# A change to a kernel

A Trainium2 kernel in Tile for eight cores. Each change is traced through the code before it is run; then its result is given, and at the end why.

## The reference

~~~python
import jax, jax.numpy as jnp
from jax import lax
import numpy as np
D_MODEL = 1024
BATCH = 1
SEQ = 2048
DEPTH = 1
CHUNK = 64
HEAD_DIM = 64
N_HEADS_SB = 4
N_HEADS_CH = 8
CONV_CH = 256
CONV_WIDTH = 3
N_PREV_CHUNKS = 8
BAND = (N_PREV_CHUNKS + 1) * CHUNK
REL_CLIP = 128
Q_BLOCK = 128
D_SB = N_HEADS_SB * HEAD_DIM
D_CH = N_HEADS_CH * HEAD_DIM
D_MIX = D_SB + D_CH + CONV_CH
D_IN = 3 * D_SB + 3 * D_CH + 3 * CONV_CH
N_OUT_GROUPS = D_MIX // HEAD_DIM
D_FF = ((8 * D_MODEL // 3 + 255) // 256) * 256
EPS = 1e-6
kernel_name = "hybrid_stickbreak_chunkattn_shortconv_block"
def rmsnorm(x, w):
    xf = x.astype(jnp.float32)
    y = xf * lax.rsqrt(jnp.mean(xf * xf, axis=-1, keepdims=True) + EPS)
    return (y * w.astype(jnp.float32)).astype(x.dtype)
def group_rmsnorm(y, w):
    b, s, _ = y.shape
    yg = y.astype(jnp.float32).reshape(b, s, N_OUT_GROUPS, HEAD_DIM)
    yg = yg * lax.rsqrt(jnp.mean(yg * yg, axis=-1, keepdims=True) + EPS)
    return (yg.reshape(b, s, D_MIX) * w.astype(jnp.float32)).astype(y.dtype)
def to_heads(t):
    b, s, _ = t.shape
    return t.reshape(b, s, -1, HEAD_DIM).transpose(0, 2, 1, 3)
def from_heads(t):
    b, h, s, d = t.shape
    return t.transpose(0, 2, 1, 3).reshape(b, s, h * d)
def stick_breaking_attention(q, k, v):
    b, h, s, d = q.shape
    n = s // Q_BLOCK
    qb = (q.astype(jnp.float32) * (d ** -0.5)).reshape(b, h, n, Q_BLOCK, d)
    kb = k.astype(jnp.float32).reshape(b, h, n, Q_BLOCK, d)
    vb = v.astype(jnp.float32).reshape(b, h, n, Q_BLOCK, d)
    idx = jnp.arange(Q_BLOCK)
    after_mat = (idx[:, None] > idx[None, :]).astype(jnp.float32)
    diag_mask = idx[None, :] < idx[:, None]
    out = jnp.zeros((b, h, n, Q_BLOCK, d), jnp.float32)
    carry = jnp.zeros((b, h, n, Q_BLOCK), jnp.float32)
    for o in range(n):
        z = jnp.einsum('bhnqd,bhnkd->bhnqk', qb[:, :, o:], kb[:, :, :n - o])
        log_rest = jax.nn.log_sigmoid(-z)
        if o == 0:
            log_rest = jnp.where(diag_mask, log_rest, 0.0)
        after = jnp.einsum('bhnqj,js->bhnqs', log_rest, after_mat) + carry[:, :, o:, :, None]
        w = jnp.exp(jax.nn.log_sigmoid(z) + after)
        if o == 0:
            w = jnp.where(diag_mask, w, 0.0)
        out = out.at[:, :, o:].add(jnp.einsum('bhnqk,bhnkd->bhnqd', w, vb[:, :, :n - o]))
        carry = carry.at[:, :, o:].add(jnp.sum(log_rest, axis=-1))
    return out.reshape(b, h, s, d).astype(v.dtype)
def chunked_relpos_attention(q, k, v, rel_bias):
    b, h, s, d = q.shape
    nc = s // CHUNK
    pad = N_PREV_CHUNKS * CHUNK
    qc = (q.astype(jnp.float32) * (d ** -0.5)).reshape(b, h, nc, CHUNK, d)
    kpad = jnp.pad(k, ((0, 0), (0, 0), (pad, 0), (0, 0))).reshape(b, h, nc + N_PREV_CHUNKS, CHUNK, d)
    vpad = jnp.pad(v, ((0, 0), (0, 0), (pad, 0), (0, 0))).reshape(b, h, nc + N_PREV_CHUNKS, CHUNK, d)
    band_idx = jnp.arange(nc)[:, None] + jnp.arange(N_PREV_CHUNKS + 1)[None, :]
    kb = kpad[:, :, band_idx].reshape(b, h, nc, BAND, d).astype(jnp.float32)
    vb = vpad[:, :, band_idx].reshape(b, h, nc, BAND, d).astype(jnp.float32)
    scores = jnp.einsum('bhcqd,bhckd->bhcqk', qc, kb)
    p = jnp.arange(CHUNK)[:, None]
    m = jnp.arange(BAND)[None, :]
    rel = jnp.clip(N_PREV_CHUNKS * CHUNK + p - m, -REL_CLIP, REL_CLIP) + REL_CLIP
    bias = rel_bias.astype(jnp.float32)[:, rel]
    valid = jnp.repeat(band_idx >= N_PREV_CHUNKS, CHUNK, axis=1)
    scores = jnp.where(valid[None, None, :, None, :], scores + bias[None, :, None], -jnp.inf)
    probs = jax.nn.softmax(scores, axis=-1)
    out = jnp.einsum('bhcqk,bhckd->bhcqd', probs, vb)
    return out.reshape(b, h, s, d).astype(v.dtype)
def short_conv_mixer(gate_b, gate_c, xc, conv_w):
    hc = gate_c * xc
    y = lax.conv_general_dilated(
        hc, conv_w[:, None, :].astype(hc.dtype), window_strides=(1,),
        padding=[(CONV_WIDTH - 1, 0)], dimension_numbers=('NWC', 'WIO', 'NWC'),
        feature_group_count=CONV_CH)
    return gate_b * y
def swiglu(x, w_gate, w_up, w_down):
    return (jax.nn.silu(x @ w_gate) * (x @ w_up)) @ w_down
def setup_float32(seed: int = 0) -> dict:
    key = jax.random.key(0)
    ks = jax.random.split(key, 14)
    f32 = jnp.float32
    def gain(k, n):
        return 1.0 + 0.02 * jax.random.normal(k, (DEPTH, n), f32)
    return {
        "x": jax.random.normal(ks[0], (BATCH, SEQ, D_MODEL), f32),
        "attn_norm_w": gain(ks[1], D_MODEL),
        "w_in": jax.random.normal(ks[2], (DEPTH, D_MODEL, D_IN), f32) * D_MODEL ** -0.5,
        "q_norm_w": gain(ks[3], HEAD_DIM),
        "k_norm_w": gain(ks[4], HEAD_DIM),
        "rel_bias": 0.1 * jax.random.normal(ks[5], (DEPTH, N_HEADS_CH, 2 * REL_CLIP + 1), f32),
        "conv_w": jax.random.normal(ks[6], (DEPTH, CONV_WIDTH, CONV_CH), f32) * CONV_WIDTH ** -0.5,
        "out_norm_w": gain(ks[7], D_MIX),
        "w_out": jax.random.normal(ks[8], (DEPTH, D_MIX, D_MODEL), f32) * D_MIX ** -0.5,
        "ffn_norm_w": gain(ks[9], D_MODEL),
        "w_gate": jax.random.normal(ks[10], (DEPTH, D_MODEL, D_FF), f32) * D_MODEL ** -0.5,
        "w_up": jax.random.normal(ks[11], (DEPTH, D_MODEL, D_FF), f32) * D_MODEL ** -0.5,
        "w_down": jax.random.normal(ks[12], (DEPTH, D_FF, D_MODEL), f32) * D_FF ** -0.5,
    }
def reference_float32(x, attn_norm_w, w_in, q_norm_w, k_norm_w, rel_bias, conv_w, out_norm_w,
              w_out, ffn_norm_w, w_gate, w_up, w_down):
    widths = [D_SB] * 3 + [D_CH] * 3 + [CONV_CH] * 3
    split_points = [int(v) for v in np.cumsum(widths)[:-1]]
    for l in range(DEPTH):
        h = rmsnorm(x, attn_norm_w[l])
        proj = h @ w_in[l]
        (q_a, k_a, v_a, q_b, k_b, v_b, g_b, g_c, x_c) = jnp.split(proj, split_points, axis=-1)
        y_sb = from_heads(stick_breaking_attention(to_heads(q_a), to_heads(k_a), to_heads(v_a)))
        qh = rmsnorm(to_heads(q_b), q_norm_w[l])
        kh = rmsnorm(to_heads(k_b), k_norm_w[l])
        y_ch = from_heads(chunked_relpos_attention(qh, kh, to_heads(v_b), rel_bias[l]))
        y_cv = short_conv_mixer(g_b, g_c, x_c, conv_w[l])
        y = group_rmsnorm(jnp.concatenate([y_sb, y_ch, y_cv], axis=-1), out_norm_w[l])
        x = x + y @ w_out[l]
        x = x + swiglu(rmsnorm(x, ffn_norm_w[l]), w_gate[l], w_up[l], w_down[l])
    return x
_drawn_inputs = setup_float32
def setup_float32(seed=0):
    import zlib
    import numpy as np
    out = dict(_drawn_inputs(seed))
    spreads = {}
    factors = {'q_norm_w': 4.525,
     'k_norm_w': 5.723,
     'out_norm_w': 3.726,
     'ffn_norm_w': 5.106,
     'rel_bias': 3.528}
    for name, (base, spread) in spreads.items():
        noise = np.random.default_rng([zlib.crc32(name.encode()), seed]).standard_normal(out[name].shape)
        drawn = base * np.exp(spread * noise) if base else spread * noise
        out[name] = __import__('jax').numpy.asarray(drawn.astype(out[name].dtype))
    for name, factor in factors.items():
        out[name] = (out[name] * factor).astype(out[name].dtype)
    return out
def setup_inputs():
    return {k: jnp.asarray(v).astype(jnp.bfloat16) for k, v in setup_float32(0).items()}
def reference(**inputs):
    out = reference_float32(**{k: v.astype(jnp.float32) for k, v in inputs.items()})
    return jax.tree.map(lambda v: v.astype(jnp.bfloat16), out)
~~~

## The kernel

This version passes the check below.

~~~python
from contextlib import ExitStack
import numpy as np
import concourse.bass as bass
import concourse.tile as tile
from concourse import mybir
from concourse.kernels.custom_comms.operand import get_peer_info
from concourse.libnrt import TRN2_NUM_CORES_PER_NODE, ArmIdentity
ARMS = [ArmIdentity(k, n=TRN2_NUM_CORES_PER_NODE) for k in range(TRN2_NUM_CORES_PER_NODE)]
AT = {a.logical: a.pa for a in ARMS}
BF = mybir.dt.bfloat16
FP = mybir.dt.float32
HF = mybir.dt.float16
AF = mybir.ActivationFunctionType
OP = mybir.AluOpType
AX = mybir.AxisListType
EPS = 1e-6
GROUPS = [list(range(8))]
NEG = -30000.0
def input_shard_spec():
    chip = ("core_a", "core_b", "hbm")
    return {"rel_bias": (None, chip, None), "x": (None, chip, None)}
def kernel(tc, ins, outs):
    nc = tc.nc
    out = outs[0]
    def dep(after, before):
        tc.add_manual_dep(
            after.ins, before.ins.name,
            mybir.DependencyInfo(mybir.DependencyClass.NoSync, mybir.DependencyReason.DATA),
            reason="order",
        )
    state = {"load": None, "phase": []}
    def act_phase(name):
        ld = nc.scalar.preload_act_table_set(name)
        for i in state["phase"]:
            dep(ld, i)
        state["load"] = ld
        state["phase"] = [ld]
    def act(*a, **k):
        i = nc.scalar.activation(*a, **k)
        dep(i, state["load"])
        state["phase"].append(i)
        return i
    with (
        tc.sbuf_pool(name="const", bufs=1) as cp,
        tc.sbuf_pool(name="wts", bufs=1) as wp,
        tc.sbuf_pool(name="act", bufs=1) as ap,
        tc.sbuf_pool(name="work", bufs=2) as kp,
        tc.tile_pool(name="dram", bufs=1, space=bass.MemoryType.DRAM) as dp,
        tc.psum_pool(name="ps", bufs=1) as pp,
        tc.manual_schedule(engines={mybir.EngineType.PE, mybir.EngineType.Activation, mybir.EngineType.DVE}),
    ):
        g = nc.gpsimd
        v = nc.vector
        mm = nc.tensor.matmul
        KQ, V0, VW = 384, 384, 132
        HAL = KQ + 2 * VW
        MSG = HAL + 4
        def et(name, dt=FP):
            return pp.tile([128, 512 if dt == FP else 1024], dt, name=name, tag="e", bufs=6)
        def ot(name):
            return pp.tile([128, 512], FP, name=name, tag="o", bufs=2)
        def rows(a):
            return a.rearrange("(r p) -> r p", p=128)
        onw = ins["out_norm_w"]
        prm0 = cp.tile([8, 128], BF, name="prm0")
        prq = cp.tile([1, 128], BF, name="prq")
        prm = cp.tile([32, 128], BF, name="prm")
        prh = cp.tile([1, 128], BF, name="prh")
        rbrow = cp.tile([1, 384], BF, name="rbrow")
        rbt = cp.tile([1, 384], BF, name="rbt")
        ident = cp.tile([128, 128], BF, name="ident")
        identh = cp.tile([128, 128], HF, name="identh")
        zer = cp.tile([128, 512], BF, name="zer")
        g.memset(ident[:], 0.0)
        g.affine_select(out=ident[:], in_=ident[:], pattern=[[-1, 128]], compare_op=OP.not_equal, fill=1.0, base=0, channel_multiplier=1)
        v.memset(zer[:], 0.0)
        v.memset(prm[:], 0.0)
        v.memset(rbt[:], 0.0)
        act_phase("natural_log_exp_and_others")
        nc.scalar.dma_start(out=prq[:, 0:64], in_=ins["q_norm_w"][0:1, :])
        nc.scalar.dma_start(out=prq[:, 64:128], in_=ins["k_norm_w"][0:1, :])
        nc.scalar.dma_start(out=rbrow[0:1, 0:257], in_=ins["rel_bias"][0, 0:1, :])
        x = ins["x"]
        xr = ap.tile([128, 2, 1024], BF, name="xr")
        for t in range(2):
            nc.sync.dma_start(out=xr[:, t, :], in_=x[0, t * 128:(t + 1) * 128, :])
        nc.sync.dma_start(out=prm0[:], in_=rows(ins["attn_norm_w"][0, :]))
        pidg = g.partition_id()
        table = np.zeros((8, 128, 16), np.float32)
        for c in range(8):
            if c < 7:
                table[c, :, 8 + c + 1] = 1.0
            table[c, :, 1] = float(c % 2)
            table[c, :, 2] = 1.0 - float(c % 2)
            table[c, :, 3] = float((c // 2) % 2)
            table[c, :, 4] = 1.0 - float((c // 2) % 2)
            for i in range(2):
                table[c, 64 + 2 * c + i, 5 + i] = -1.0
                table[c, 96 + 2 * c + i, 5 + i] = -1.0
        tab = nc.inline_tensor(table, name="core_table")
        ct = cp.tile([128, 16], FP, name="ct")
        v.tensor_copy(out=identh[:], in_=ident[:])
        g.dma_start(out=ct[:], in_=tab[bass.ds(pidg, 1), :, :].rearrange("c p n -> (c p) n"))
        w_in = ins["w_in"][0].rearrange("(k p) n -> p k n", p=128)
        wi = {}
        def w8(shape, name):
            return wp.tile(shape, BF, name=name, tag="w8", bufs=9)
        def ldw(*parts):
            t = w8([128, 8, 512], "wi")
            o = 0
            for a, n in parts:
                nc.sync.dma_start(out=t[:, :, o:o + n], in_=w_in[:, :, a:a + n])
                for q in range(0, n, 64):
                    wi[a + q] = (t, o + q)
                o += n
        def wcol(k, c0, n):
            t, o = wi[c0]
            return t[:, k, o:o + n]
        ldw((0, 512))
        ldw((768, 256), (1280, 256))
        ldw((1024, 256), (1536, 256))
        ldw((1792, 512))
        ldw((512, 256), (2304, 256))
        ldw((2560, 512))
        anti = cp.tile([128, 128], BF, name="anti")
        blk = cp.tile([128, 128], BF, name="blk")
        wm65 = cp.tile([65, 128], BF, name="wm65")
        negT = cp.tile([128, 128], HF, name="negT")
        dmask = kp.tile([128, 128], FP, name="dmask", tag="b2", bufs=4)
        farm = cp.tile([128, 64], BF, name="farm")
        fark = cp.tile([128, 64], BF, name="fark")
        cw = cp.tile([128, 144], HF, name="cw")
        H = cp.tile([128, 256], BF, name="H")
        def sel(t, base, pat, cm, cmp, fill):
            g.affine_select(out=t[:], in_=t[:], pattern=pat, compare_op=cmp, fill=fill, base=base, channel_multiplier=cm)
        g.memset(anti[:], 0.0)
        sel(anti, -127, [[1, 128]], 1, OP.not_equal, 1.0)
        g.memset(negT[:], -1.0)
        sel(negT, 0, [[-1, 128]], 1, OP.is_ge, 0.0)
        g.memset(dmask[:], 1.0)
        sel(dmask, 0, [[1, 128]], -1, OP.is_gt, 0.0)
        srcA = ap.tile([128, 8, MSG], HF, name="srcA", tag="t8a", bufs=1)
        recvA = ap.tile([128, 8, MSG], HF, name="recvA", tag="t11", bufs=1)
        qa = ap.tile([128, 2048], HF, name="qa")
        ka = ap.tile([128, 2048], HF, name="ka")
        mp = ap.tile([128, 16, 65], BF, name="mp")
        mx = cp.tile([128, 16], FP, name="mx")
        mxd = cp.tile([128, 16], FP, name="mxd")
        g.memset(mp[:], 0.0)
        g.memset(wm65[0:64, :], 1.0 / 64)
        g.memset(wm65[64:65, :], EPS)
        g.memset(farm[0:64, :], 0.0)
        g.memset(farm[64:128, :], NEG)
        g.memset(fark[0:64, :], NEG)
        g.memset(fark[64:128, :], 0.0)
        g.memset(cw[:], 0.0)
        g.memset(cw[:, 64:80], 1.0)
        g.memset(cw[:, 96:112], 1.0)
        g.memset(qa[64:128, :], 0.0)
        g.memset(ka[64:128, :], 0.0)
        g.memset(ka[64:65, :], 1.0)
        g.dma_start(out=prm[8:16, :], in_=rows(ins["ffn_norm_w"][0, :]))
        g.dma_start(out=prm[16:24, :], in_=rows(onw[0, :]))
        g.dma_start(out=prm[24:30, :], in_=ins["conv_w"][0].rearrange("w (r p) -> (w r) p", p=128))
        g.dma_start(out=prh[0:1, 0:64], in_=onw[0:1, bass.ds(pidg * 64 + 256, 64)])
        g.dma_start(out=prh[0:1, 64:128], in_=onw[0:1, bass.ds((pidg // 2) * 64, 64)])
        cols = cp.tile([128, 40], FP, name="cols")
        nw = cp.tile([128, 8], FP, name="nw")
        pw = et("pw")
        def warm(n, cnt=512):
            for _ in range(n):
                mm(pw[:, 0:cnt], lhsT=zer[:, 0:128], rhs=zer[:, 0:cnt], start=True, stop=True)
        warm(9)
        xT = ap.tile([128, 8, 256], HF, name="xT", tag="t4a", bufs=1)
        def rms_sq(src, n, d, tag):
            junk = kp.tile([128, 1024], BF, name="junk", tag="b2", bufs=4)
            st = kp.tile([128, 4], FP, name="st" + tag, bufs=4)
            h = d // 2
            v.tensor_tensor_reduce(out=junk[0:n, h:d], in0=src[:, h:d], in1=src[:, h:d], scale=1.0 / d, scalar=EPS,
                                   op0=OP.mult, op1=OP.add, accum_out=st[0:n, 3:4])
            return st, junk
        def rms_rows(src, n, d, st, junk):
            h = d // 2
            act(junk[0:n, 0:h], src[:, 0:h], AF.Square, accum_out=st[0:n, 0:1])
            act(st[0:n, 1:2], st[0:n, 0:1], AF.Ln, bias=st[0:n, 3:4], scale=1.0 / d)
            act(st[0:n, 2:3], st[0:n, 1:2], AF.Exp, scale=-0.5)
            return st[0:n, 2:3]
        def bcol(c0, n, m):
            return cols[:, c0:c0 + n].unsqueeze(2).to_broadcast([128, n, m])
        xss = []
        pt = et("pt", BF)
        nc.tensor.transpose(pt[:, 0:8], prm0[:, :], ident[0:8, 0:8])
        sqx = [rms_sq(xr[:, t, :], 128, 1024, "x") for t in range(2)]
        for t in range(2):
            r = rms_rows(xr[:, t, :], 128, 1024, *sqx[t])
            xs = kp.tile([128, 1024], HF, name="xs", tag="b2", bufs=4)
            v.tensor_scalar(out=xs[:], in0=xr[:, t, :], scalar1=r, scalar2=None, op0=OP.mult)
            xss.append(xs)
            if t == 0:
                v.tensor_copy(out=nw[:], in_=pt[:, 0:8])
        for t in range(2):
            px = et("px", HF)
            for k in range(8):
                nc.tensor.transpose(px[:, k * 128:(k + 1) * 128], xss[t][:, k * 128:(k + 1) * 128], identh[:])
            warm(3)
            nk = 5
            v.tensor_tensor(out=xT[:, 0:nk, t * 128:(t + 1) * 128], in0=px[:, 0:nk * 128].rearrange("p (k n) -> p k n", k=nk),
                            in1=nw[:, 0:nk].unsqueeze(2).to_broadcast([128, nk, 128]), op=OP.mult)
            for k in range(nk, 8):
                act(xT[:, k, t * 128:(t + 1) * 128], px[:, k * 128:(k + 1) * 128], AF.Copy, scale=nw[:, k:k + 1])
        def mm2(po_, lo, c0, c1):
            for k in range(8):
                for half_, cc_ in ((0, c0), (1, c1)):
                    mm(po_[half_ * 64:half_ * 64 + 64, lo:lo + 256], lhsT=wcol(k, cc_, 64), rhs=xT[:, k, 0:256], start=(k == 0), stop=(k == 7))
        def mm1(po_, lo, c0):
            for k in range(8):
                mm(po_[:, lo:lo + 256], lhsT=wcol(k, c0, 128), rhs=xT[:, k, 0:256], start=(k == 0), stop=(k == 7))
        v.memset(blk[:], 0.0)
        v.memset(blk[0:64, 0:64], 1.0 / 64)
        v.memset(blk[64:128, 64:128], 1.0 / 64)
        v.memset(mx[:], 3.0e38)
        v.memset(srcA[64:128, :, 256:384], 0.0)
        for t in range(2):
            v.memset(srcA[:, :, V0 + t * VW + 64:V0 + t * VW + 65], 1.0)
            v.memset(srcA[:, :, V0 + t * VW + 129:V0 + t * VW + 132], 0.0)
        sA5 = srcA[0:64].rearrange("p (i e u) c -> p i e u c", i=2, e=2)
        pk = et("pk")
        for i in range(2):
            mm1(pk, i * 256, 256 + 128 * i)
        for e in range(2):
            act(sA5[:, :, e, 0, 0:256], pk[e * 64:e * 64 + 64].rearrange("p (i c) -> p i c", i=2), AF.Copy)
        v.tensor_copy(out=sA5[:, :, :, 1, 0:256].rearrange("p i e c -> p (i e) c"), in_=sA5[:, :, :, 0, 0:256].rearrange("p i e c -> p (i e) c"))
        pq = et("pq")
        for i in range(2):
            mm1(pq, i * 256, 128 * i)
        for e in range(2):
            dst = sA5[:, :, e, :, 256:384]
            src = pq[e * 64:e * 64 + 64].rearrange("p (i u c) -> p i u c", i=2, u=2)
            if e == 0:
                v.tensor_scalar(out=dst, in0=src, scalar1=0.125, scalar2=None, op0=OP.mult)
            else:
                act(dst, src, AF.Copy, scale=0.125)
        v.tensor_copy(out=srcA[64:128, :, 0:256].rearrange("p s (i c) -> p s i c", i=2),
                      in_=ct[64:128, 5:7].unsqueeze(1).unsqueeze(3).to_broadcast([64, 8, 2, 128]))
        def exchange(recv, src, acquire=None):
            with tc.collective(replica_groups=GROUPS, shared_outs=[recv], sems=1) as cc:
                inc = cc.remote_dma_broadcast_einops(recv, src, remote_sem=cc.sems[0], rearrange="R p S c -> S p R c")
                cc.wait_inc(cc.sems[0], inc, acquire=[recv])
        exchange(recvA[:, :, 0:KQ], srcA[:, :, 0:KQ])
        srcB = ap.tile([128, 8, 256], HF, name="srcB", tag="t4b", bufs=1)
        recvB = ap.tile([128, 8, 256], HF, name="recvB")
        pend = []
        def qk_norm():
            pb_, sq_, p_ = pend.pop(0)
            pm = et("pm")
            mm(pm[:], lhsT=blk[:], rhs=sq_[:], start=True, stop=True)
            rs = kp.tile([128, 512], FP, name="rs", tag="rs", bufs=2)
            act(rs[:], pm[:], AF.Ln, bias=EPS)
            act(rs[:], rs[:], AF.Exp, scale=-0.5)
            v.scalar_tensor_tensor(out=srcB[:, p_ * 2:p_ * 2 + 2, :].rearrange("p s c -> p (s c)"), in0=pb_[:],
                                   scalar=wqk[:, 0:1], in1=rs[:], op0=OP.mult, op1=OP.mult)
        for piece in range(4):
            pb = et("pb")
            for s in range(2):
                S = piece * 2 + s
                mm2(pb, s * 256, 768 + 64 * S, 1280 + 64 * S)
            sq = kp.tile([128, 512], BF, name="sq", tag="P", bufs=5)
            act(sq[:], pb[:], AF.Square)
            if piece == 0:
                ptq = et("ptq", BF)
                nc.tensor.transpose(ptq[:, 0:1], prq[:, :], ident[0:1, 0:1])
                wqk = cp.tile([128, 1], FP, name="wqk")
                v.tensor_scalar(out=wqk[0:64, :], in0=ptq[0:64, 0:1], scalar1=0.125, scalar2=None, op0=OP.mult)
                v.tensor_copy(out=wqk[64:128, :], in_=ptq[64:128, 0:1])
            if pend:
                qk_norm()
            pend.append((pb, sq, piece))
            if piece == 1:
                rbc = cp.tile([1, 1], FP, name="rbc")
                v.tensor_copy(out=rbc[:], in_=rbrow[0:1, 256:257])
                v.tensor_scalar(out=rbt[0:1, 0:257], in0=rbrow[0:1, 0:257], scalar1=rbc[:, 0:1], scalar2=None, op0=OP.subtract)
                rbd = dp.tile([1, 384], BF, name="rbd")
                nc.sync.dma_start(out=rbd[:], in_=rbt[:])
                rbv = rbd[:]
                nc.sync.dma_start(out=H[:], in_=bass.AP(rbv.tensor, rbv.offset + 1, [[1, 128], [1, 256]]))
        vt = [srcA[:, :, V0 + t * VW:V0 + (t + 1) * VW] for t in range(2)]
        pvc = []
        for t in range(2):
            pc_ = et("pvc")
            for k in range(8):
                mm(pc_[:], lhsT=xT[:, k, t * 128:(t + 1) * 128], rhs=wcol(k, 1792, 512), start=(k == 0), stop=(k == 7))
            pvc.append(pc_)
            if t == 0:
                qk_norm()
                exchange(recvB[:], srcB[:])
                act_phase("softplus")
                Me = cp.tile([128, 128], HF, name="Me")
                Mo = cp.tile([128, 128], HF, name="Mo")
                Ne = cp.tile([128, 128], BF, name="Ne")
                No = cp.tile([128, 128], BF, name="No")
                v.tensor_scalar(out=Me[:], in0=dmask[:], scalar1=ct[:, 2:3], scalar2=ct[:, 1:2], op0=OP.mult, op1=OP.add)
                v.tensor_scalar(out=Mo[:], in0=dmask[:], scalar1=ct[:, 1:2], scalar2=None, op0=OP.mult)
                v.tensor_scalar(out=Ne[:], in0=Me[:], scalar1=1.0, scalar2=-NEG, op0=OP.subtract, op1=OP.mult)
                v.tensor_scalar(out=No[:], in0=Mo[:], scalar1=1.0, scalar2=-NEG, op0=OP.subtract, op1=OP.mult)
                MM, NM = (Me, Mo), (Ne, No)
            v.tensor_copy(out=vt[t][:, :, 0:64], in_=pc_[:].rearrange("p (s d) -> p s d", s=8))
        sbs = ExitStack()
        sbp = sbs.enter_context(tc.sbuf_pool(name="sb", bufs=1))
        pC = [ot("pC") for b in range(2)]
        for b in range(2):
            mm(pC[b][:], lhsT=zer[:, 0:128], rhs=zer[:], start=True, stop=False)
        def kA(kb):
            return recvA[:, kb // 2, (kb % 2) * 128:(kb % 2) * 128 + 128]
        def qA(lo_j, hi_j):
            return recvA[:, lo_j:hi_j, 256:384]
        sp = {}
        cpend = []
        def carry():
            kb, lo_j, hi_j = cpend.pop(0)
            b = lo_j // 4
            mm(pC[b][:, (lo_j - 4 * b) * 128:(hi_j - 4 * b) * 128], lhsT=cw[:, 16 - kb:144 - kb], rhs=sp[kb][:, (lo_j - kb // 2) * 128:(hi_j - kb // 2) * 128],
               start=False, stop=(kb == 0))
        def sb1(kb, lo_j, hi_j):
            j0 = kb // 2
            n = (hi_j - lo_j) * 128
            pz = et("pz")
            mm(pz[:, 0:n], lhsT=kA(kb), rhs=qA(lo_j, hi_j), start=True, stop=True)
            if kb not in sp:
                sp[kb] = sbp.tile([128, (8 - j0) * 128], HF, name=f"sp{kb}")
            o = (lo_j - j0) * 128
            act(sp[kb][:, o:o + n], pz[:, 0:n], AF.Softplus)
            if lo_j == j0:
                g.tensor_tensor(out=sp[kb][:, 0:128], in0=sp[kb][:, 0:128], in1=MM[kb % 2][:], op=OP.mult)
            cpend.append((kb, lo_j, hi_j))
            if len(cpend) > 4:
                carry()
        pieces = []
        for kb in range(15, -1, -1):
            j0 = kb // 2
            if j0 < 4:
                pieces += [(kb, 4, 8), (kb, j0, 4)]
            else:
                pieces += [(kb, j0, 8)]
        def sbn(n):
            for _ in range(n):
                if pieces:
                    sb1(*pieces.pop(0))
        sbn(2)
        for t in range(2):
            pvs = et("pvs")
            for k in range(8):
                mm(pvs[:, 0:256], lhsT=xT[:, k, t * 128:(t + 1) * 128], rhs=wcol(k, 512, 256), start=(k == 0), stop=(k == 7))
            v.tensor_copy(out=vt[t][:, :, 65:129].rearrange("p (h u) d -> p h u d", u=2),
                          in_=pvs[:, 0:256].rearrange("p (h d) -> p h d", h=4).unsqueeze(2).to_broadcast([128, 4, 2, 64]))
            sbn(2)
        pth = et("pth", BF)
        nc.tensor.transpose(pth[:, 0:1], prh[:, :], ident[0:1, 0:1])
        ptc = et("ptc", BF)
        nc.tensor.transpose(ptc[:, 0:32], prm[:, :], ident[0:32, 0:32])
        v.tensor_copy(out=cols[:, 0:31], in_=ptc[:, 0:31])
        v.tensor_copy(out=cols[:, 31:32], in_=pth[:, 0:1])
        v.tensor_tensor(out=cols[0:64, 32:33], in0=cols[0:64, 31:32], in1=ct[0:64, 2:3], op=OP.mult)
        v.tensor_tensor(out=cols[0:64, 33:34], in0=cols[0:64, 31:32], in1=ct[0:64, 1:2], op=OP.mult)
        v.tensor_tensor(out=cols[64:128, 34:35], in0=cols[64:128, 31:32], in1=ct[64:128, 4:5], op=OP.mult)
        v.tensor_tensor(out=cols[64:128, 35:36], in0=cols[64:128, 31:32], in1=ct[64:128, 3:4], op=OP.mult)
        yc = ap.tile([128, 2, 256], BF, name="yc")
        sqc = kp.tile([128, 512], BF, name="sqc", tag="sqc", bufs=1)
        ycf = kp.tile([128, 512], FP, name="ycf", tag="ycf", bufs=1)
        hcs = {}
        def conv1(c):
            pg, px_ = et("pg"), et("pxc")
            for p_, c0 in ((pg, 2560), (px_, 2816)):
                for k in range(8):
                    mm(p_[:, 0:256], lhsT=wcol(k, c0 + c * 128, 128), rhs=xT[:, k, :], start=(k == 0), stop=(k == 7))
            gc = kp.tile([128, 256], FP, name="gc", tag="b2", bufs=4)
            act(gc[:], pg[:, 0:256], AF.Copy)
            hc = kp.tile([128, 258], FP, name="hc", tag="hc", bufs=2)
            v.tensor_tensor(out=hc[:, 2:258], in0=px_[:, 0:256], in1=gc[:], op=OP.mult)
            v.tensor_tensor(out=srcA[:, :, HAL + 2 * c:HAL + 2 * c + 2], in0=hc[:, 256:258].unsqueeze(1).to_broadcast([128, 8, 2]),
                            in1=ct[:, 8:16].unsqueeze(2).to_broadcast([128, 8, 2]), op=OP.mult)
            hcs[c] = hc
        def conv2(c):
            hc = hcs[c]
            pgb = et("pgb")
            for k in range(8):
                mm(pgb[:, 0:256], lhsT=wcol(k, 2304 + c * 128, 128), rhs=xT[:, k, :], start=(k == 0), stop=(k == 7))
            v.tensor_reduce(out=hc[:, 0:2], in_=recvA[:, :, HAL + 2 * c:HAL + 2 * c + 2].rearrange("p r c -> p c r"), axis=AX.X, op=OP.add)
            cv = kp.tile([128, 256], FP, name="cv", tag="cv", bufs=1)
            v.tensor_scalar(out=cv[:], in0=hc[:, 0:256], scalar1=cols[:, 24 + c:25 + c], scalar2=None, op0=OP.mult)
            v.scalar_tensor_tensor(out=cv[:], in0=hc[:, 1:257], scalar=cols[:, 26 + c:27 + c], in1=cv[:], op0=OP.mult, op1=OP.add)
            v.scalar_tensor_tensor(out=cv[:], in0=hc[:, 2:258], scalar=cols[:, 28 + c:29 + c], in1=cv[:], op0=OP.mult, op1=OP.add)
            hcs[c] = cv
            v.tensor_tensor(out=ycf[:, c * 256:(c + 1) * 256], in0=pgb[:, 0:256], in1=hcs[c][:], op=OP.mult)
            act(sqc[:, c * 256:(c + 1) * 256], ycf[:, c * 256:(c + 1) * 256], AF.Square)
        mrow = []
        dg = {}
        def rowneg():
            q0 = mrow.pop(0)
            pr = et("pr")
            for i in range(4):
                mm(pr[0:65, i * 128:(i + 1) * 128], lhsT=mp[:, q0 + i, :], rhs=ident[:], start=True, stop=True)
            v.tensor_copy(out=qa[64:65, q0 * 128:q0 * 128 + 512], in_=pr[64:65, :])
        def ch1(t):
            if t % 4 == 0:
                dg["d"] = et("pD")
            pD = dg["d"]
            d0 = (t % 4) * 128
            lo = max(0, t - 4)
            off = 4 - (t - lo)
            qt = qa[:, t * 128:(t + 1) * 128]
            if t > 0:
                pS = et("pS")
                mm(pS[:, off * 128:512], lhsT=qt, rhs=ka[:, lo * 128:t * 128], start=True, stop=False)
                if t >= 4:
                    mm(pS[:, 0:64], lhsT=ident[:], rhs=farm[:], start=False, stop=False)
                mm(pS[:, 384:512], lhsT=H[:, 128:256], rhs=anti[:], start=False, stop=True)
            mm(pD[:, d0:d0 + 128], lhsT=qt, rhs=ka[:, t * 128:(t + 1) * 128], start=True, stop=False)
            mm(pD[:, d0:d0 + 128], lhsT=H[:, 0:128], rhs=anti[:], start=False, stop=True)
            if t > 0:
                v.tensor_reduce(out=mx[:, t:t + 1], in_=pS[:, off * 128:512], axis=AX.X, op=OP.max, negate=True)
            if t % 4 == 3:
                q0 = t - 3
                v.tensor_reduce(out=mxd[:, q0:q0 + 4], in_=pD[:].rearrange("p (i c) -> p i c", i=4), axis=AX.X, op=OP.max, negate=True)
                v.tensor_tensor(out=mp[:, q0:q0 + 4, 64:65], in0=mx[:, q0:q0 + 4].unsqueeze(2), in1=mxd[:, q0:q0 + 4].unsqueeze(2), op=OP.min)
                mrow.append(q0)
            elif t % 4 == 1 and mrow:
                rowneg()
        v.memset(H[0:64, 0:64], NEG)
        v.tensor_copy(out=qa[0:64, :], in_=recvB[0:64, :, :].rearrange("p r c -> p (r c)"))
        v.tensor_copy(out=ka[0:64, :], in_=recvB[64:128, :, :].rearrange("p r c -> p (r c)"))
        conv1(0)
        sbn(1)
        conv1(1)
        exchange(recvA[:, :, V0:MSG], srcA[:, :, V0:MSG])
        sbn(1)
        extra = {5: lambda: conv2(0), 7: lambda: conv2(1)}
        for t in range(11):
            ch1(t)
            sbn(2)
            if t in extra:
                extra[t]()
        sbn(24)
        while cpend:
            carry()
        act_phase("natural_log_exp_and_others")
        wo = wp.tile([128, 8, 1024], BF, name="wo")
        g.tensor_copy(out=wo[:, :, 0:1], in_=recvB[:, :, 0:1])
        nc.sync.dma_start(out=wo[:], in_=ins["w_out"][0].rearrange("(r p) n -> p r n", p=128))
        wgv = ins["w_gate"][0].rearrange("(k p) n -> p k n", p=128)
        wuv = ins["w_up"][0].rearrange("(k p) n -> p k n", p=128)
        fw = []
        for f2 in range(11):
            t = w8([128, 8, 2, 256], "fw")
            if f2 < 9:
                g.tensor_copy(out=t[:, 0, :, 0:1], in_=recvB[:, 0:2, 0:1])
            nc.sync.dma_start(out=t[:, :, 0, :], in_=wgv[:, :, f2 * 256:(f2 + 1) * 256])
            nc.sync.dma_start(out=t[:, :, 1, :], in_=wuv[:, :, f2 * 256:(f2 + 1) * 256])
            fw.append(t)
        wdv = ins["w_down"][0].rearrange("(k p) n -> p k n", p=128)
        wd = []
        for a in range(0, 22, 4):
            n = min(4, 22 - a)
            t = w8([128, 4, 1024], "wd")
            nc.sync.dma_start(out=t[:, 0:n, :], in_=wdv[:, a:a + n, :])
            wd.append(t)
        def split(b):
            js = slice(b * 4, b * 4 + 4)
            tmp = kp.tile([128, 512], HF, name="ctmp", tag="P", bufs=5)
            act(tmp[96:112, :], pC[b][96:112, :], AF.Copy)
            v.tensor_copy(out=recvA[64:80, js, 256:384], in_=pC[b][64:80, :].rearrange("p (j c) -> p j c", j=4))
            v.tensor_tensor(out=recvA[96:112, js, 256:384], in0=pC[b][96:112, :].rearrange("p (j c) -> p j c", j=4),
                            in1=tmp[96:112, :].rearrange("p (j c) -> p j c", j=4), op=OP.subtract)
        srcC = ap.tile([128, 8, 256], BF, name="srcC", tag="t4a", bufs=1)
        recvC = ap.tile([128, 8, 256], BF, name="recvC")
        recvS = ap.tile([128, 8, 128], BF, name="recvS")
        srcS = ap.tile([128, 8, 128], BF, name="srcS")
        po = {}
        so = {}
        def chunk_item(gi, n_, kb, last):
            q0 = gi * 4
            t0, t1 = max(kb, q0), min(kb + 4, q0 + 3)
            n = (t1 - t0 + 1) * 128
            c0 = (t0 - q0) * 128
            def front():
                pT = et("pT")
                lst = [(0, n, ka[:, kb * 128:(kb + 1) * 128], qa[:, t0 * 128:t0 * 128 + n])]
                b1 = min(kb + 1, t1)
                if b1 >= t0:
                    nb = (b1 - t0 + 1) * 128
                    h0 = (t0 - kb) * 128
                    lst.append((0, nb, anti[:], H[:, h0:h0 + nb]))
                if kb + 4 <= t1:
                    f0 = (kb + 4 - t0) * 128 + 64
                    lst.append((f0, f0 + 64, ident[:], fark[:]))
                for i, (lo, hi, l, r) in enumerate(lst):
                    mm(pT[:, lo:hi], lhsT=l, rhs=r, start=(i == 0), stop=(i == len(lst) - 1))
                P = kp.tile([128, 512], HF, name="P", tag="P", bufs=5)
                act(P[:, 0:n], pT[:, 0:n], AF.Exp)
                return P
            def back(P):
                if n_ == 0:
                    po[gi] = et("po")
                mm(po[gi][0:65, c0:c0 + n], lhsT=recvA[:, kb // 2, V0 + (kb % 2) * VW:V0 + (kb % 2) * VW + 65], rhs=P[:, 0:n], start=(n_ == 0), stop=last)
                if last:
                    sqo = kp.tile([65, 512], BF, name="sqo", tag="sqo", bufs=2)
                    act(sqo[:], po[gi][0:65, :], AF.Square)
                    later.append([2, lambda: chunk_norm(gi, sqo)])
            return front, back
        def chunk_norm(gi, sqo):
            pmo = et("pmo")
            mm(pmo[:], lhsT=wm65[:], rhs=sqo[:], start=True, stop=True)
            rso = kp.tile([128, 512], FP, name="rso", tag="rs", bufs=2)
            act(rso[0:64, :], pmo[0:64, :], AF.Ln)
            act(rso[0:64, :], rso[0:64, :], AF.Exp, scale=-0.5)
            for e in range(2):
                v.scalar_tensor_tensor(out=srcC[e * 64:e * 64 + 64, gi * 2:gi * 2 + 2, :].rearrange("p s c -> p (s c)"), in0=po[gi][0:64, :],
                                       scalar=cols[0:64, 32 + e:33 + e], in1=rso[0:64, :], op0=OP.mult, op1=OP.mult)
            if gi == 3:
                exchange(recvC[:], srcC[:])
        def sb_item(kb, lo_j, hi_j):
            j0 = kb // 2
            ja = max(j0, lo_j)
            n = (hi_j - ja) * 128
            def front():
                pE = et("pE")
                mm(pE[:, 0:n], lhsT=kA(kb), rhs=qA(ja, hi_j), start=True, stop=False)
                if ja == j0:
                    mm(pE[:, 0:128], lhsT=ident[:], rhs=NM[kb % 2][:], start=False, stop=False)
                mm(pE[:, 0:n], lhsT=negT[:], rhs=sp[kb][:, (ja - j0) * 128:(hi_j - j0) * 128], start=False, stop=True)
                W = kp.tile([128, 512], HF, name="W", tag="P", bufs=5)
                act(W[:, 0:n], pE[:, 0:n], AF.Exp)
                return W
            def back(W):
                b = lo_j // 4
                if kb == 2 * hi_j - 1:
                    so[b] = ot("oS")
                    mm(so[b][:], lhsT=zer[:, 0:128], rhs=zer[:], start=True, stop=False)
                vb = V0 + (kb % 2) * VW + 1
                mm(so[b][:, (ja - lo_j) * 128:(hi_j - lo_j) * 128], lhsT=recvA[:, kb // 2, vb:vb + 128], rhs=W[:, 0:n], start=False, stop=(kb == 0))
                if kb == 0:
                    sqs = kp.tile([128, 512], BF, name="sqs", tag="sqo", bufs=2)
                    act(sqs[:], so[b][:], AF.Square)
                    later.append([2, lambda: sb_norm(b, sqs)])
            return front, back
        def sb_norm(b, sqs):
            pms = et("pms")
            mm(pms[:], lhsT=blk[:], rhs=sqs[:], start=True, stop=True)
            rss = kp.tile([128, 512], FP, name="rss", tag="rs", bufs=2)
            act(rss[64:128, :], pms[64:128, :], AF.Ln, bias=EPS)
            act(rss[64:128, :], rss[64:128, :], AF.Exp, scale=-0.5)
            for e in range(2):
                v.scalar_tensor_tensor(out=srcS[e * 64:e * 64 + 64, b * 4:b * 4 + 4].rearrange("p s c -> p (s c)"), in0=so[b][64:128, :],
                                       scalar=cols[64:128, 34 + e:35 + e], in1=rss[64:128, :], op0=OP.mult, op1=OP.mult)
        def conv_norm():
            pmc = et("pmc")
            mm(pmc[:], lhsT=blk[:], rhs=sqc[:], start=True, stop=True)
            rsc = kp.tile([128, 512], FP, name="rsc", tag="rs", bufs=2)
            act(rsc[:], pmc[:], AF.Ln, bias=EPS)
            act(rsc[:], rsc[:], AF.Exp, scale=-0.5)
            for c in range(2):
                v.scalar_tensor_tensor(out=yc[:, c, :], in0=ycf[:, c * 256:(c + 1) * 256], scalar=cols[:, 22 + c:23 + c],
                                       in1=rsc[:, c * 256:(c + 1) * 256], op0=OP.mult, op1=OP.mult)
        ci, s1, s0 = [], [], []
        for gi in range(4):
            q0 = gi * 4
            kbs = [q0] + [kb for kb in range(max(0, q0 - 4), q0 + 4) if kb != q0]
            for n_, kb in enumerate(kbs):
                ci.append(chunk_item(gi, n_, kb, n_ == len(kbs) - 1))
        for kb in range(15, -1, -1):
            s1.append(sb_item(kb, 4, 8))
        for kb in range(7, -1, -1):
            s0.append(sb_item(kb, 0, 4))
        items = ci[:12]
        for a, b in zip(ci[12:], s1):
            items += [a, b]
        items += s0
        later = [[1, lambda: ch1(11)], [2, lambda: ch1(12)], [3, lambda: split(1)], [4, lambda: ch1(13)], [5, lambda: split(0)],
                 [6, lambda: ch1(14)], [7, lambda: ch1(15)], [9, rowneg], [11, conv_norm]]
        live = []
        while mrow:
            rowneg()
        def step():
            for l in later:
                l[0] -= 1
            while later and later[0][0] <= 0:
                later.pop(0)[1]()
        for f, b in items:
            live.append((b, f()))
            if len(live) > 2:
                bb, w = live.pop(0)
                bb(w)
                step()
        for bb, w in live:
            bb(w)
        yC = ap.tile([128, 4, 256], BF, name="yC")
        rC = recvC[:].rearrange("p (i e) c -> p i e c", e=2)
        v.tensor_tensor(out=yC[:], in0=rC[:, :, 0, :], in1=rC[:, :, 1, :], op=OP.add)
        py = {}
        for t in range(2):
            tok = slice(t * 128, (t + 1) * 128)
            for b in range(2):
                py[t, b] = et("py")
            passes = [(yc[:, c, tok], wo[:, 6 + c, :]) for c in range(2)]
            passes += [(ident[:], xr[:, t, :])]
            passes += [(yC[:, i, tok], wo[:, 2 + i, :]) for i in range(4)]
            for i, (l, w) in enumerate(passes):
                for b in range(2):
                    mm(py[t, b][:], lhsT=l, rhs=w[:, b * 512:(b + 1) * 512], start=(i == 0), stop=False)
                if t == 0 and i == 2:
                    while later:
                        later.pop(0)[1]()
        exchange(recvS[:], srcS[:])
        yS = ap.tile([128, 2, 256], BF, name="yS")
        rS = recvS[:].rearrange("p (i e t) c -> p i e t c", i=2, e=2)
        v.tensor_tensor(out=yS[:].rearrange("p i (t c) -> p i t c", t=2), in0=rS[:, :, 0, :, :], in1=rS[:, :, 1, :, :], op=OP.add)
        sbs.close()
        ffs = ExitStack()
        fp = ffs.enter_context(tc.sbuf_pool(name="ffn", bufs=2, reuse_waits="tile"))
        x1 = ap.tile([128, 2, 1024], FP, name="x1", tag="t8a", bufs=1)
        hT = ap.tile([128, 2, 8, 128], BF, name="hT", tag="t4b", bufs=1)
        sts, hss = [], []
        pw = ot("pw2")
        def fnorm(t):
            st = sts[t]
            v.tensor_tensor(out=st[:, 2:3], in0=st[:, 0:1], in1=st[:, 1:2], op=OP.add)
            act(st[:, 2:3], st[:, 2:3], AF.Ln, bias=EPS, scale=1.0 / 1024)
            act(st[:, 3:4], st[:, 2:3], AF.Exp, scale=-0.5)
            hs = kp.tile([128, 1024], BF, name="hs", tag="b2", bufs=4)
            v.tensor_scalar(out=hs[:, 0:512], in0=py[t, 0][:], scalar1=st[:, 3:4], scalar2=None, op0=OP.mult)
            if t == 0:
                v.tensor_scalar(out=hs[:, 512:1024], in0=py[t, 1][:], scalar1=st[:, 3:4], scalar2=None, op0=OP.mult)
            else:
                act(hs[:, 512:1024], py[t, 1][:], AF.Copy, scale=st[:, 3:4])
            hss.append(hs)
        def ftrans(t):
            for b in range(2):
                phx = et("phx", BF)
                for k in range(4):
                    nc.tensor.transpose(phx[:, k * 128:(k + 1) * 128], hss[t][:, b * 512 + k * 128:b * 512 + (k + 1) * 128], ident[:])
                v.tensor_tensor(out=hT[:, t, b * 4:b * 4 + 4, :], in0=phx[:, 0:512].rearrange("p (k n) -> p k n", k=4),
                                in1=bcol(8 + b * 4, 4, 128), op=OP.mult)
        for t in range(2):
            tok = slice(t * 128, (t + 1) * 128)
            st = kp.tile([128, 4], FP, name="stf", bufs=2)
            sts.append(st)
            for b in range(2):
                for i in range(2):
                    mm(py[t, b][:], lhsT=yS[:, i, tok], rhs=wo[:, i, b * 512:(b + 1) * 512], start=False, stop=(i == 1))
                junk = kp.tile([128, 512], BF, name="junkf", tag="P", bufs=5)
                act(junk[:], py[t, b][:], AF.Square, accum_out=st[:, b:b + 1])
            if t == 0:
                fnorm(0)
        warm(5)
        ftrans(0)
        fnorm(1)
        warm(2)
        act_phase("silu_and_others")
        aT = ap.tile([128, 22, 256], BF, name="aT", tag="t11", bufs=1)
        pfs = {}
        NS = 2
        def gate_up(f, t=None):
            if f not in pfs:
                pfs[f] = ot("pf") if f < NS else et("pf")
            pf = pfs[f]
            for j in range(2):
                for k in range(8):
                    w = fw[f // 2][:, k, j, (f % 2) * 128:(f % 2) * 128 + 128]
                    if t is None:
                        mm(pf[:, j * 256:(j + 1) * 256], lhsT=w, rhs=hT[:, :, k, :], start=(k == 0), stop=(k == 7))
                    else:
                        mm(pf[:, j * 256 + t * 128:j * 256 + (t + 1) * 128], lhsT=w, rhs=hT[:, t, k, :], start=(k == 0), stop=(k == 7))
        def swish(f):
            sg = kp.tile([128, 256], FP, name="sg", tag="rs", bufs=2)
            act(sg[:], pfs[f][:, 0:256], AF.Silu)
            v.tensor_tensor(out=aT[:, f, :], in0=pfs[f][:, 256:512], in1=sg[:], op=OP.mult)
        NS = 2
        for f in range(NS):
            gate_up(f, 0)
        ftrans(1)
        for t in range(2):
            for b in range(2):
                v.tensor_copy(out=x1[:, t, b * 512:(b + 1) * 512], in_=py[t, b][:])
        for f in range(NS):
            gate_up(f, 1)
            swish(f)
        for f in range(NS, 22):
            gate_up(f)
            swish(f)
        ov = out[0].rearrange("(r t p) n -> t p r n", r=8, t=2)
        pieces = [(0, 0, 512), (0, 512, 512), (1, 0, 512), (1, 512, 384), (1, 896, 128)]
        evs = [w8([128, 8, n], "ev") for t, c, n in pieces[:3]]
        ev3 = fp.tile([128, 8, 384], BF, name="ev3", bufs=1)
        ev4 = fp.tile([128, 8, 128], BF, name="ev4", bufs=1)
        evs += [ev3, ev4]
        yos = []
        for t, c, n in pieces:
            pd = et("pd")
            for f in range(22):
                mm(pd[:, 0:n], lhsT=aT[:, f, t * 128:(t + 1) * 128], rhs=wd[f // 4][:, f % 4, c:c + n], start=(f == 0), stop=(f == 21))
            yo = kp.tile([128, n], BF, name="yo%d" % c, tag="P", bufs=5)
            v.tensor_tensor(out=yo[:], in0=pd[:, 0:n], in1=x1[:, t, c:c + n], op=OP.add)
            yos.append(yo)
        with tc.collective(replica_groups=GROUPS, shared_outs=[e[:] for e in evs], sems=5) as cc:
            for arm in tc.SwitchCoreId([mybir.EngineType.Pool, mybir.EngineType.SP], n=TRN2_NUM_CORES_PER_NODE):
                rank = arm.logical % 8
                base = arm.logical - rank
                if rank:
                    to = get_peer_info(arm.pa, AT[base])
                    for i, yo in enumerate(yos):
                        cc.remote_dma(evs[i][:, rank, :], yo[:], remote_sem=cc.sems[i], pid=to.peer_pid,
                                      routing_id=to.peer_routing_id, dma_engine_mask=to.peer_dma_mask)
                else:
                    cc.wait_entry_barrier(synchronizes=[e[:] for e in evs])
                    inc = sum(get_peer_info(AT[base + r], arm.pa).peer_dma_mask.bit_count() for r in range(1, 8))
                    for i, (t, c, n) in enumerate(pieces):
                        cc.wait_inc(cc.sems[i], inc, acquire=[evs[i][:]])
                        nc.sync.dma_start(out=ov[t, :, 0:1, c:c + n], in_=yos[i][:].unsqueeze(1))
                        nc.sync.dma_start(out=ov[t, :, 1:8, c:c + n], in_=evs[i][:, 1:8, :])
        ffs.close()
~~~

## The check

Each version is built for the chip and then run in the instruction-level simulator with its race detector on. The run must end, and the outputs must be finite and agree with the reference within bounds. A version can fail by a data race, a semaphore race, a deadlock, NaN or inf, wrong values, a read of memory that it has not written, or a refusal by the build. The simulator fills memory that was never written with NaN and refuses most reads of bytes that still belong to an earlier tile. Tile gives a tile its slot at its first write; tiles of one tag take their slots in the order in which the code first writes them, while other ready work may be reordered; a deadlock over slots is found when the kernel is built. The race detector takes semaphore waits and drains, with what follows from them, as order. Queue order serves between TensorE's matmuls and transposes, except in the row-tile case below; on another engine it does not order a compute instruction's write after an earlier compute instruction's read, whatever the distance. It also counts as data races, when nothing orders them, two engines on one PSUM bank and 32-partition quadrant, reads included; two matmuls from different row tiles of one tiling mode into one bank and quadrant; and two Pool instructions in which different Q7 cores both read or both write the same 16 partitions, the cores being counted from each operand's start partition. A wait on an engine's compute instruction covers its earlier compute instructions. Most reads of SBUF or PSUM bytes last written under another tensor's name are refused, padding included.

## Change 1, to the kernel above

~~~diff
--- before.py
+++ after.py
@@ -399,7 +399,7 @@
             pr = et("pr")
             for i in range(4):
                 mm(pr[0:65, i * 128:(i + 1) * 128], lhsT=mp[:, q0 + i, :], rhs=ident[:], start=True, stop=True)
-            v.tensor_copy(out=qa[64:65, q0 * 128:q0 * 128 + 512], in_=pr[64:65, :])
+            act(qa[64:65, q0 * 128:q0 * 128 + 512], pr[64:65, :], AF.Copy)
         def ch1(t):
             if t % 4 == 0:
                 dg["d"] = et("pD")
@@ -433,10 +433,10 @@
         conv1(1)
         exchange(recvA[:, :, V0:MSG], srcA[:, :, V0:MSG])
         sbn(1)
-        extra = {5: lambda: conv2(0), 7: lambda: conv2(1)}
-        for t in range(11):
+        extra = {5: lambda: conv2(0), 6: lambda: conv2(1)}
+        for t in range(7):
             ch1(t)
-            sbn(2)
+            sbn(3)
             if t in extra:
                 extra[t]()
         sbn(24)
@@ -467,7 +467,7 @@
             js = slice(b * 4, b * 4 + 4)
             tmp = kp.tile([128, 512], HF, name="ctmp", tag="P", bufs=5)
             act(tmp[96:112, :], pC[b][96:112, :], AF.Copy)
-            v.tensor_copy(out=recvA[64:80, js, 256:384], in_=pC[b][64:80, :].rearrange("p (j c) -> p j c", j=4))
+            act(recvA[64:80, js, 256:384], pC[b][64:80, :].rearrange("p (j c) -> p j c", j=4), AF.Copy)
             v.tensor_tensor(out=recvA[96:112, js, 256:384], in0=pC[b][96:112, :].rearrange("p (j c) -> p j c", j=4),
                             in1=tmp[96:112, :].rearrange("p (j c) -> p j c", j=4), op=OP.subtract)
         srcC = ap.tile([128, 8, 256], BF, name="srcC", tag="t4a", bufs=1)
@@ -570,20 +570,26 @@
             s1.append(sb_item(kb, 4, 8))
         for kb in range(7, -1, -1):
             s0.append(sb_item(kb, 0, 4))
-        items = ci[:12]
-        for a, b in zip(ci[12:], s1):
-            items += [a, b]
-        items += s0
-        later = [[1, lambda: ch1(11)], [2, lambda: ch1(12)], [3, lambda: split(1)], [4, lambda: ch1(13)], [5, lambda: split(0)],
-                 [6, lambda: ch1(14)], [7, lambda: ch1(15)], [9, rowneg], [11, conv_norm]]
+        items = ci[:4]
+        ci = ci[4:]
+        while ci:
+            items.append(ci.pop(0))
+            if s1:
+                items.append(s1.pop(0))
+        items += s1 + s0
+        later = [[0, lambda: split(1)], [1, lambda: ch1(7)], [2, lambda: ch1(8)], [3, lambda: split(0)], [4, lambda: ch1(9)], [5, lambda: ch1(10)],
+                 [6, lambda: ch1(11)], [7, rowneg], [8, lambda: ch1(12)], [10, lambda: ch1(13)],
+                 [12, lambda: ch1(14)], [14, lambda: ch1(15)], [17, rowneg], [22, conv_norm]]
         live = []
         while mrow:
             rowneg()
         def step():
             for l in later:
                 l[0] -= 1
-            while later and later[0][0] <= 0:
-                later.pop(0)[1]()
+            due = [l for l in later if l[0] <= 0]
+            for l in due:
+                later.remove(l)
+                l[1]()
         for f, b in items:
             live.append((b, f()))
             if len(live) > 2:
~~~

### Trace

1. Hunks in the diff's order.
 - `rowneg`: the copy from `pr[64:65, :]` to row 64 of `qa` moves from VectorE to ScalarE (tag "e", `qa` partition 64, 512 columns).
 - Score loop: `range(11)` becomes `range(7)`, `sbn(2)` becomes `sbn(3)`, and `conv2(1)` moves from t=7 to t=6. It touches `pieces`, `cpend`, `sp`, `pD`, `mx`, `mxd`, `mp`, `mrow`.
 - `split`: the copy of `pC[b][64:80, :]` into `recvA[64:80, js, 256:384]` moves to ScalarE.
 - `items`: only `ci[:4]` comes first, then `ci` and `s1` alternate, then `s0`. `later` now carries ch1(7) to ch1(15), two splits, two `rowneg` and `conv_norm`.
 - `step`: it collects every due entry instead of popping from the head only.

2. `rowneg` on ScalarE. Input and output both have one partition, 64, and 512 elements. ScalarE may read fp32 from PSUM and write SBUF, as the Trainium skill states on its PSUM page. `qa` is HF, as before. `AF.Copy` is already run by `conv1` under "softplus" and by `split` under the later set, and the skill's ScalarE page lists copy as filler in every set. The matmul, copy and later reads are tracked by Tile. This closes.

3. `split` on ScalarE. Output `recvA[64:80, js, 256:384]` has shape 16 x 4 x 128, and the input is rearranged to the same. Partition start is 64 on both sides. Two ScalarE reads and one VectorE read of `pC[b]` meet in one bank. The VectorE read is at partitions 96 to 112 and needs `tmp` from the first ScalarE read. The second ScalarE read is in quadrant 2, while the VectorE read is in quadrant 3. A different quadrant does not collide. This closes.

4. Do all `pieces` get issued? kb 15 to 8 give 8 pieces and kb 7 to 0 give 16, so 24. Before the loop `sbn(2)`, two more `sbn(2)`, and two `sbn(1)` take 8. Sixteen remain, and seven trips of `sbn(3)` take up to 21. The list is empty during t=5, and `while cpend: carry()` follows. `split` therefore finds finished `pC` sums. This closes.

5. What is left in `mrow` after the loop? ch1(3) appends 0. ch1(5) has `t % 4 == 1 and mrow`, so it pops 0 and writes row 64 of `qa` for tiles 0 to 3. ch1(4) opens a new `pD`, and ch1(6) leaves it open. `mrow` is empty, so `while mrow: rowneg()` does nothing. Row 64 for tiles 4 to 15 still holds zero from `g.memset(qa[64:128, :], 0.0)`.

6. Slots of tag "e". The open `pD` of t=4 to 6 needs ch1(7) to finish. Meanwhile one `po`, possibly the previous `po` awaiting its norm, and one transient `pT`, `pE`, `pS`, `pr` or norm tile are live. `pT` and `pE` are finished by their `act` in `front`. Tiles with accessors still to come stay below six, so no slot cycle shows.

7. The new `step`. `later.remove(l)` compares the count, then the function. The two `rowneg` entries differ in count (7 and 17 initially, always ten apart), so the right one goes. Norm entries appended inside the loop over `items` have count 2, are decremented in the step that follows their own `back`, and run one step later. This closes.

8. Timing of steps. `live.append((b, f()))` issues the front first, and `step()` runs only when `len(live) > 2`. Item 0: no step. Item 1: no step. Item 2: back(0), step 1. Item 3: step 2. Item 4: its front, then step 3. Item 5: its front, then step 4. So the front of item i follows only steps 1 to i-2.

9. What each step runs. Step 1: split(1) (count 0 becomes -1) and ch1(7), which appends 4 to `mrow`. Step 2: ch1(8), which has t%4 = 0, so no `rowneg`. Step 3: split(0). Step 4: ch1(9), whose `elif t % 4 == 1 and mrow` pops 4 and at last writes row 64 of tiles 4 to 7. Step 6: ch1(11) appends 8; step 7: `rowneg` for 8. Step 14: ch1(15) appends 12; step 17: `rowneg` for 12.

10. Does each group's front come after its `rowneg`? `ci` has 4 items for gi=0, then 8 each for gi=1, 2, 3. gi=0 is items 0 to 3, whose row was written at ch1(5). Then `ci.pop(0)` alternates with `s1.pop(0)`, so item 4 is the first of gi=1, with `kbs[0] = 4`. Its front comes after step 2. The row for tiles 4 to 7 is written at step 4, after front 5. Item 4 thus reads `qa[:, 512:1024]` with row 64 equal to zero. Tile orders the later write after this read, so there is no race, but the value is the unshifted one.

11. The other groups. Item 6 (gi=1, kb=0) comes after step 4 and sees the maximum. gi=2 starts at item 4 + 16 = 20, after step 18, and its row was written at step 7. gi=3 starts at item 36, after step 34, and step 17 wrote its row. In the version before the change, gi=1 was safe because ch1(9) ran inside the loop before any item. Only item 4 is early.

12. The `s1` items need split(1): the first is item 5, after step 3, and split(1) is in step 1. `s0` comes after step 3 too. Those are in order.

13. What does item 4 compute? `n_ == 0`, kb=4, t0=4, t1=7, n=512. `pT` holds raw scores with row 64 of `ka` at one and row 64 of `qa` at zero, plus the bias. Then `act(P[:, 0:n], pT[:, 0:n], AF.Exp)` writes P in HF. The factors on the norm gains are 4.525 and 5.723. With q scaled by 0.125 and normalised vectors of length about 8, scores spread about 4.525 x 5.723 = 26. Half precision ends at 65504, that is, a score of about 11.1. Roughly a third of the unmasked entries exceed this, many reaching 60 or more.

14. Consequence. P has inf. The back multiplies it with V of mixed sign and accumulates into `po[1]`, so inf minus inf gives NaN, and the ones column gives inf. `sqo` is inf or NaN, `chunk_norm` takes Ln and Exp(-0.5 of it), giving zero or NaN, and zero times inf is NaN too. `srcC` slots for gi=1 are exchanged, added in `yC` and multiplied by `wo`, so the outputs hold NaN. If a conversion clamped at 65504 instead, the blocks of one softmax would carry different shifts and the values would be wrong; the Trainium skill does not say which conversion holds.

15. Weighing. The engine moves, the slots, the carry order and the splits close. The certain fault, on every schedule, is the front of item 4 reading row 64 of `qa` two steps before `rowneg` for tiles 4 to 7. No wait is missing, so neither a race nor a deadlock precedes it, and the zero is written memory. The forecast is inf in the half-precision P and NaN after it, with finite wrong values as the alternative.

Verdict before the run: it produces NaN or inf (chance of passing: 3 in 100).

### Result

The version produced NaN or inf.

~~~text
concourse.bass_interp.WorkerFailure: Worker process crashed during simulation: 3 (exit code 1), 4 (exit code 1), 5 (exit code 1), 6 (exit code 1), 7 (exit code 1), 8 (exit code 1)
Worker 3 raised bass_rust.NonfiniteError: dt.float32@pT_937_set:[[512, 128], [1, 512]]_acted has 10 nonfinite elements, 0.0152587890625%
(The other workers' errors are in this exception's `raised`, and on stderr.)
~~~

## Trying a fix

Step 10 of the trace found it: item 4 reads row 64 of `qa` at zero. Worker 3's `pT_937` spans 128 x 512, as that front's `n` does; 10 of 65536 is 0.0152587890625%. `rowneg` must run in step 2, between `ch1(7)` and front 4.

~~~diff
--- before.py
+++ after.py
@@ -578,5 +578,5 @@
                 items.append(s1.pop(0))
         items += s1 + s0
-        later = [[0, lambda: split(1)], [1, lambda: ch1(7)], [2, lambda: ch1(8)], [3, lambda: split(0)], [4, lambda: ch1(9)], [5, lambda: ch1(10)],
+        later = [[0, lambda: split(1)], [1, lambda: ch1(7)], [2, rowneg], [2, lambda: ch1(8)], [3, lambda: split(0)], [4, lambda: ch1(9)], [5, lambda: ch1(10)],
                  [6, lambda: ch1(11)], [7, rowneg], [8, lambda: ch1(12)], [10, lambda: ch1(13)],
                  [12, lambda: ch1(14)], [14, lambda: ch1(15)], [17, rowneg], [22, conv_norm]]
~~~

`ch1(7)` appends 4 in step 1, `rowneg` pops it in step 2, and item 4's front follows. `ch1(9)` then finds `mrow` empty, and the entries at 7 and 17 still pop 8 and 12. The three `rowneg` entries keep different counts, so `remove` takes the right one. One short-lived `pr` joins tag "e", well under six slots. A fault in the later schedule that the NaN hid is the main risk. Chance of passing: 88 in 100.

The patched version passed the check.

The run confirms that with row 64 for tiles 4 to 7 written in step 2 the check passes; the patched version was not run on a chip. The patch cures the fault and keeps every hunk of the change. The try's "must run in step 2" is too strict: an entry of count 1 placed after `ch1(7)` would also come before item 4's front. Running `ch1(7)` in the score loop would also serve, because `while mrow:` would then drain its entry.

## Why change 1 failed

The deciding rule comes from the code: row 64 of `qa`, the negated row maximum, must be written before any front of that query group reads it. Before the change `range(11)` protected these lines, since `ch1(9)` called `rowneg` in the loop, ahead of every item.

On a chip the harm is real, though not run: this block is weighted without the shift that the other blocks of the same softmax get, so values are wrong whatever the overflow does.

The trace in hindsight. The forecast was right; step 10 decided it, and the step counts in 8, 9 and 11 recount correctly.

Step 15 looks for the first nonfinite values too late, in "inf in the half-precision P": the message reports them already in the fp32 result on `pT`. Its "finite wrong values as the alternative" did not come about in this check, which stopped at that fp32 result. Step 13's third of entries above 11.1 is sound arithmetic but would be some 20000 elements, against 10 reported; 88.7, where the fp32 exp overflows, is the limit that fits. Step 14's NaN chain was not run.

The patched version keeps both ScalarE moves, the selection of due entries in `step`, the shortened score loop and the interleaving, which settles those doubts for the simulator.

To carry over. When a producer moves from a finished loop into a countdown list beside a software pipeline, compare the step that runs its last write with the step before which the first consumer's front is issued. Check too what a drain loop such as `while mrow:` now finds.
